# A change to a kernel

A Trainium2 kernel in raw Bass. Each change is traced through the code before it is run; then its result is given, and at the end why.

## The inputs

From the reference program:

~~~python
D_MODEL = 1024
BATCH = 1
SEQ = 512
DEPTH = 1
D_MIX = D_MODEL
HEAD_DIM = 64
GDN_HEADS = (D_MIX // 2) // HEAD_DIM
GDN_WIDTH = GDN_HEADS * HEAD_DIM
CONV_K = 4
CHUNK = 64
SWA_Q_HEADS = (D_MIX // 2) // HEAD_DIM
SWA_KV_HEADS = 2
SWA_GROUP = SWA_Q_HEADS // SWA_KV_HEADS
SWA_Q_WIDTH = SWA_Q_HEADS * HEAD_DIM
SWA_KV_WIDTH = SWA_KV_HEADS * HEAD_DIM
WINDOW = 128
BLOCK = 128
ROPE_THETA = 10000.0
N_GROUPS = 4
EXPERTS_PER_GROUP = 8
N_EXPERTS = N_GROUPS * EXPERTS_PER_GROUP
TOP_K = 2
D_EXPERT = D_MODEL // 4
EPS = 1e-6
IN_WIDTHS = (GDN_WIDTH, GDN_WIDTH, GDN_WIDTH, GDN_WIDTH, GDN_HEADS, GDN_HEADS,
             SWA_Q_WIDTH, SWA_KV_WIDTH, SWA_KV_WIDTH)
IN_WIDTH = sum(IN_WIDTHS)
MIX_OUT_WIDTH = GDN_WIDTH + SWA_Q_WIDTH
HEAD_DIM_2 = 128
HEADS_PER_GROUP = 4
DILATED_GROUPS = ((128, 1), (512, 4), (2048, 16))
N_GROUPS_2 = 3
N_ATTN_HEADS = N_GROUPS_2 * HEADS_PER_GROUP
ATTN_QKV_WIDTH = N_ATTN_HEADS * HEAD_DIM_2
BAND_BLOCK = 128
LRU_WIDTH = D_MODEL
def setup_inputs(seed=0):
    out = dict(first_inputs(seed))
    for name, value in second_inputs(seed + 1).items():
        if name != "x":
            out[name + "_2"] = value
    return out
def setup_inputs(seed=0):
    import zlib
    import numpy as np
    out = dict(_drawn_inputs(seed))
    spreads = {}
    factors = {'q_norm': 5.17,
     'k_norm': 5.405,
     'sinks': 63.76,
     'b_group': 22.529,
     'b_router': 7.832,
     'lru_b_x_2': 8.0,
     'lru_b_a_2': 8.0,
     'ffn2_norm_post_2': 3.785}
    for name, (base, spread) in spreads.items():
        noise = np.random.default_rng([zlib.crc32(name.encode()), seed]).standard_normal(out[name].shape)
        drawn = base * np.exp(spread * noise) if base else spread * noise
        out[name] = __import__('jax').numpy.asarray(drawn.astype(out[name].dtype))
    for name, factor in factors.items():
        out[name] = (out[name] * factor).astype(out[name].dtype)
    return out
~~~

## The kernel

This version passes the check below. Parts that the changes do not touch are left out, as marked.

~~~python
from contextlib import ExitStack
import numpy as np
import concourse.bass as bass
from concourse import mybir
F32 = mybir.dt.float32
F32R = mybir.dt.float32r
I32 = mybir.dt.int32
U32 = mybir.dt.uint32
BF16 = mybir.dt.bfloat16
ALU = mybir.AluOpType
ACT = mybir.ActivationFunctionType
AX_X = mybir.AxisListType.X
P = 128
T = 512
D = 1024
NT = T // P
KD = D // P
HD = 64
H = 8
NPAIR = H // 2
# ... lines 21 to 31 left out
RING = 6
SLOT = 2048
# ... lines 34 to 92 left out
def build(nc, a, const_dram, out):
    ctx = ExitStack()
    with ctx:
# ... lines 96 to 102 left out
        SUCCESSOR = {
            "d_scores": ("w_scores", 16), "d_s_taken": ("w_s_taken", 16), "d_max": ("w_max", 16),
            "d_p": ("w_p", 16), "d_p_turned": ("w_p_turned", 16), "d_pT": ("w_pT_ready", 16),
            "d_values": ("w_values", 16), "d_o_taken": ("w_o_taken", NT), "d_ps0": ("g_turned", 4 * c),
            "d_taken0": ("g_T_even", v), "d_taken1": ("g_T_odd", v), "d_v_taken": ("g_T1", v),
            "d_vT_turned": ("z_taken", 1),
# ... lines 109 to 125 stand in the diff
        }
        def before(name):
            return SUCCESSOR[name][1] if name in SUCCESSOR else 0
        def S(name):
            if name in SUCCESSOR:
                return S(SUCCESSOR[name][0])
            if name not in sems:
                sems[name] = ctx.enter_context(nc.semaphore(name))
            return sems[name]
        tally = {}
        def nxt(e, name, by=1):
            key = (str(e.engine), name)
            tally[key] = tally.get(key, before(name)) + by
            e.wait_ge(S(name), tally[key])
# ... lines 140 to 145 left out
        def con(name):
            at, n = WHERE[name]
            return K[:, at:at + n]
        ident, ones, eps = con("ident"), con("ones"), con("eps")
        one = con("one")
        ring = sb("ring", [P, RING, SLOT])
# ... lines 152 to 158 left out
        ss = sb("ss", [P, NT])
        rstd = sb("rstd", [P, NT])
        ARENA = 29900
# ... lines 162 to 167 stand in the diff
                                           ("hT_high", [P, KD * T])]:
            split[name] = ctx.enter_context(nc.sbuf_tensor(name + "_split", shape, F32R))
        bank = [ctx.enter_context(nc.psum_tensor(f"bank{i}", [P, 512], F32)) for i in range(8)]
        def region(at, width, pattern=None, base=None, **kw):
            r = (A if base is None else base)[:, at:at + width]
            return r.rearrange(pattern, **kw) if pattern else r
        hflat = hT[:, :, :].rearrange("p k t -> p (k t)")
        ROWS = {}
        at = 0
        for name, n in (("a_log", H), ("dt_bias", H), ("gdn_out_norm", HD), ("q_norm", HD), ("k_norm", HD),
                        ("sinks", H), ("b_group", N_GRP), ("b_router", N_EXP)):
# ... lines 179 to 240 left out
        def chunked(v, n):
            dims = " ".join("abcd"[:len(v.shape)])
            flat = v.rearrange(f"{dims} -> ({dims})")
# ... lines 244 to 279 left out
        def pe_small(pe):
            nxt(pe, "ident_loaded", 16)
            nxt(pe, "vectors_loaded", 16 * len(VEC1))
            pe.transpose(bank[0][:, 0:120], vec1[0:120, :], ident[0:120, 0:120]).then_inc(S("vectors_turned"), 1)
            nxt(pe, "vectors2_loaded", 16 * len(VEC2))
            pe.transpose(bank[1][:, 0:88], vec2[0:88, :], ident[0:88, 0:88]).then_inc(S("vectors_turned"), 1)
# ... lines 286 to 343 left out
        def act_ada2(act, u):
            act.wait_ge(S("slots_used"), FIRST["ada2"] + u + 1)
            act.activation(ada_row[0:1, 256 * u:256 * u + 256], bank[7][0:1, 0:256], ACT.Copy)\
               .then_inc(S("ada_taken"), 1)
        def pe_ada2_turn(pe):
# ... lines 349 to 352 left out
            mm.then_inc(S("ada_turned"), 1)
# ... lines 354 to 356 left out
        def act_norm(act, junk, scale, shift, high=None, x_new=False, mod_first=False):
# ... lines 358 to 366 left out
            for k in range(0, KD, 2):
# ... lines 368 to 370 left out
                else:
                    i = act.activation(hT[:, k, :], bank[k][:, :], ACT.Identity, bias=shift[:, k:k + 1],
                                       scale=scale[:, k:k + 1])
# ... lines 374 to 384 left out
        def dve_norm(dve, xn, scale, shift, high=None, high_number=0):
            dve_xn(dve, xn)
            dve_scale(dve, scale, shift, high, high_number)
        def dve_scale(dve, scale, shift, high=None, high_number=0):
# ... lines 389 to 429 left out
        kbG = region(12288, 2048, "p (t n) -> p t n", n=512)
        z = region(14336, 2048, "p (t n) -> p t n", n=512)
        mixed = region(16384, 4096, "p (t n) -> p t n", n=D)
# ... lines 433 to 496 left out
        def act_proj1(act):
            for m in range(NM):
# ... lines 499 to 505 left out
                act.activation(convin[:, j, 3:3 + T], bank[j][:, :], ACT.Copy).then_inc(S("conv_in"), 1)
                if m >= 2:
                    act.activation(convT[:, m - 2, :], convacc[:, j, :], ACT.Silu).then_inc(S("silu_done"), 1)
            for m in (NM - 2, NM - 1):
                nxt(act, "conv_done")
                act.activation(convT[:, m, :], convacc[:, m % 2, :], ACT.Silu).then_inc(S("silu_done"), 1)
        def dve_proj1(dve):
            dve.memset(convin[:, :, 0:3], 0.0)
            at, _ = col("conv_w", VEC1)
            for m in range(NM):
# ... lines 516 to 527 left out
                i.then_inc(S("conv_done"), 1)
# ... lines 529 to 537 left out
            i.then_inc(S("sq_taken"), 1)
# ... lines 539 to 541 left out
            dve.drain().then_inc(S("proj1_done"), 1)
        def pe_qkv(pe):
            nxt(pe, "silu_done", NM)
            for t in range(NT):
                for g in range(3):
# ... lines 547 to 551 left out
                    mm.then_inc(S("qkv_turned"), 1)
# ... lines 553 to 591 left out
        def act_swa_prep(act):
# ... lines 593 to 596 left out
            act.activation(w_r, w_ss, ACT.Sqrt, bias=eps, scale=1.0 / HD).then_inc(S("w_roots"), 1)
# ... lines 598 to 600 left out
        def dve_swa_prep(dve):
# ... lines 602 to 640 left out
            for t in range(NT):
                for heads, src in ((H, sq4[:, t]), (2, sk3[:, t, :].rearrange("p (h e) -> p h e", e=HD))):
# ... lines 643 to 646 left out
                    base = 1024 * (t % 2) + (0 if heads == H else 2048)
# ... lines 648 to 663 left out
        def pe_swa_turn(pe):
# ... lines 665 to 672 left out
            mm.then_inc(S("w_turned"), 1)
# ... lines 674 to 686 left out
        def pe_swa(pe):
# ... lines 688 to 697 left out
            def turn(u):
                n, j = UNITS[u]
                nxt(pe, "w_p")
                for i in range(2):
                    for b in range(span(n)[1] // P):
                        mm = pe.transpose(bank[4 + u % 2][:, (2 * i + b) * P:(2 * i + b + 1) * P],
                                          Pw[:, u % 2, i, b * P:(b + 1) * P], ident)
                mm.then_inc(S("w_p_turned"), 1)
            def values(u):
# ... lines 707 to 711 left out
                for i in range(2):
                    h = 2 * j + i
                    for b in range(w // P):
                        mm = pe.matmul(bank[6][:, h * HD:(h + 1) * HD], PwT[:, u % 2, i, b * P:(b + 1) * P],
                                       skv[:, n0 + b, 128 + HD * (h // 4):128 + HD * (h // 4) + HD],
# ... lines 717 to 719 left out
            nxt(pe, "w_kT")
            scores(0)
# ... lines 722 to 729 stand in the diff
            pe_ada2_turn(pe)
        def dve_swa(dve):
            mask = con("window")
            for u, (n, j) in enumerate(UNITS):
                _, w = span(n)
                c = slice(2 * u, 2 * u + 2)
# ... lines 736 to 738 left out
                for i in range(2):
                    s = dve.scalar_tensor_tensor(Pw[:, u % 2, i, 0:w], bank[2 * (u % 2) + i][:, 0:w], HD ** -0.5,
# ... lines 741 to 789 left out
        a_in, b_in = ab[:, :, 0:H], ab[:, :, H:2 * H]
        def th(at):
            return sm(at, 32, "p (t h) -> p t h", t=NT)
        g_u, g_e, g_s, g_z, g_q, g_g, g_beta, g_G, g_expG, g_kdec, g_ea = (th(216 + 32 * i) for i in range(11))
        g_dec = sm(568, 32, "p (t c j) -> p t c j", t=NT, c=2)
# ... lines 795 to 798 left out
        squares = region(0, 4096, "p (t n) -> p t n", t=NT)
        qg = region(0, 2048, "p (t n) -> p t n", t=NT)
# ... lines 801 to 809 stand in the diff
        def dve_log1p(dve, e, z_, q_, shape_out):
            dve.tensor_scalar(q_, e, 2.0, None, ALU.add)
# ... lines 812 to 827 left out
        def dve_gdn_prep(dve):
# ... lines 829 to 836 left out
            dve.scalar_tensor_tensor(g_g, g_s, -1.0, g_ea, ALU.mult, ALU.mult).then_inc(S("g_ready"), 1)
# ... lines 838 to 843 left out
            dve.tensor_tensor(g_kdec, bank[0][:, 32:64].rearrange("p (t h) -> p t h", t=NT), g_G, ALU.subtract)\
               .then_inc(S("g_G"), 1)
# ... lines 846 to 868 left out
        def act_gdn_prep(act):
# ... lines 870 to 876 left out
            act.activation(g_r, g_ss, ACT.Sqrt, bias=eps).then_inc(S("g_roots"), 1)
            nxt(act, "g_G")
            act.activation(g_expG, g_G, ACT.Exp)
            act.activation(g_kdec, g_kdec, ACT.Exp)
            for c in range(2):
                for i in range(2):
                    r = slice(64 * i, 64 * i + 64)
                    src = bank[0][r, 64 + 32 * c:96 + 32 * c].rearrange("p (t j i) -> p t j i", t=NT, i=2)
                    act.activation(g_dec[r, :, c, :], src[:, :, :, i], ACT.Exp)
            act.drain().then_inc(S("g_exps"), 1)
        def pe_gdn_prep(pe):
            nxt(pe, "g_ready")
            g = g_g.rearrange("p t h -> p (t h)")
            for i, name in enumerate(("cumsum", "chunk_all", "chunk0", "chunk1")):
# ... lines 891 to 1076 stand in the diff
            act.activation(z, z, ACT.Silu)
            nxt(act, "g_oss")
            act.activation(g_or, g_os, ACT.Sqrt, bias=eps, scale=1.0 / HD)
            act.drain().then_inc(S("g_oroot"), 1)
        def dve_gdn_end(dve):
            nxt(dve, "g_osq")
            dve.tensor_reduce(g_os, squares[:, :, 0:512].rearrange("p t (h e) -> p t h e", e=HD), AX_X, ALU.add)\
               .then_inc(S("g_oss"), 1)
            nxt(dve, "g_oroot")
# ... lines 1086 to 1249 left out
        def act_route(act):
# ... lines 1251 to 1254 left out
            act.activation(r_w2, r_m2, ACT.Exp).then_inc(S("r_wexp"), 1)
            for k in range(KD):
                nxt(act, "m_x_ps", 2 if k else 1)
                act.activation(m_xT[:, k, 0:512], bank[2 * k % 8][:, :], ACT.Copy).then_inc(S("m_x_even"), 1)
            nxt(act, "m_x_ps")
            for s in range(0, 8, 2):
                nxt(act, "r_C_turned", 2 if s else 1)
                act.activation(m_CT[:, s, :], bank[s][:, :], ACT.Copy).then_inc(S("r_CT_even"), 1)
# ... lines 1263 to 1272 left out
        def dve_route(dve):
# ... lines 1274 to 1298 left out
            dve.tensor_tensor(r_m2, r_m2, r_m1, ALU.subtract).then_inc(S("r_diff"), 1)
# ... lines 1300 to 1338 left out
            for t in range(NT):
                first, second = m_C[:, t, :], m_eq[:, t, :]
# ... lines 1341 to 1476 left out
        MORE = -(-T // CAP) - 1
# ... lines 1478 to 1480 left out
        def dve_more_list(dve):
            n = MORE * N_EXP
            flag, prefix, expert, place = (region(23096 + n * i, n, "p (e q) -> p e q", q=MORE) for i in range(4))
            sel, val = (region(23096 + 4 * n + ITEMS * n * i, ITEMS * n, "p (i j) -> p i j", j=n) for i in range(2))
            shape = [P, ITEMS, n]
            def flat(x):
                return x.rearrange("p e q -> p (e q)")
# ... lines 1488 to 1740 left out
        def act_gain(act, name, after=None):
# ... lines 1742 to 1869 left out
        def qkv_place(n, j):
            g, name, i = n // 6, n % 6 // 2, n % 2
            dst = (d_q[g], d_k[g], d_vT)[name]
            return unphased(dst[:, 2 * i + j, :], DILATIONS[g]), DILATIONS[g]
        DUNITS = [(0, n, hs, max(n - 1, 0), P if n == 0 else 2 * P) for n in range(NT) for hs in ((0, 1), (2, 3))]
# ... lines 1875 to 1882 left out
        def record(u):
            g, i, hs, k0, w = DUNITS[u]
            return comb[0][:, i, :] if g == 0 else rec[:, i, :]
        def pe_scores(pe, u):
            g, i, hs, k0, w = DUNITS[u]
# ... lines 1888 to 1893 left out
        def pe_p_turn(pe, u):
            g, i, hs, k0, w = DUNITS[u]
# ... lines 1896 to 1899 left out
        def pe_values(pe, u):
            g, i, hs, k0, w = DUNITS[u]
# ... lines 1902 to 1955 left out
        def exps(act, u):
            g, i, hs, k0, w = DUNITS[u]
# ... lines 1958 to 1963 left out
        def turned_copy(act, u):
            g, i, hs, k0, w = DUNITS[u]
# ... lines 1966 to 2038 left out
        def dve_scores(dve, u):
            g, i, hs, k0, w = DUNITS[u]
# ... lines 2041 to 2056 left out
        def dve_outputs(dve, u):
            g, i, hs, k0, w = DUNITS[u]
# ... lines 2059 to 2110 left out
        def pool_mix(pool):
            for n in range(OUT2):
                if n in SPLIT:
                    mix_low(pool, n)
                for step in (2 * n - 4, 2 * n - 3):
# ... lines 2116 to 2118 left out
                    g, i, hs, k0, w = DUNITS[u]
# ... lines 2120 to 2128 left out
                    if i == 3:
                        for b in range(4):
                            pool.wait_ge(S(f"rec_stored{b}"), (16 if g == 1 else 80) + before(f"rec_stored{b}"))
# ... lines 2132 to 2139 left out
        def dve_combine(dve):
# ... lines 2141 to 2149 left out
            dve.drain().then_inc(S("c_diff"), 1)
# ... lines 2151 to 2171 left out
            dve.drain().then_inc(S("attn_ready"), 1)
        def act_combine(act):
# ... lines 2174 to 2176 left out
            act.drain().then_inc(S("c_exp"), 1)
# ... lines 2178 to 2182 left out
        def pe_combine(pe):
# ... lines 2184 to 2187 left out
            mm.then_inc(S("attn_turned"), 1)
# ... lines 2189 to 2206 left out
        def pe_lru(pe):
            nxt(pe, "attnT_ready")
            w_lru = [mix_raw(pe, LRU + which) for which in range(2)]
            pe.wait_ge(S("l_conv"), KD + before("l_conv"))
            for m in range(KD):
# ... lines 2212 to 2221 left out
                if m < KD - 1:
                    mm.then_inc(S("l_gate_ps"), 1)
                else:
                    mm.then_inc(S("slots_used"), 1)
        def pe_attn(pe):
            for i in range(4):
                w = mix_raw(pe, ATTN + i)
                for j in range(2):
# ... lines 2230 to 2237 left out
                    if j == 0:
                        mm.then_inc(S("m_attn_ps"), 1)
                    else:
                        mm.then_inc(S("slots_used"), 1)
        def act_lru(act):
            nxt(act, "l_c")
            for m in range(KD):
# ... lines 2245 to 2251 left out
                act.drain().then_inc(S("l_gates"), 1)
                act.activation(l_t[:, m, :], l_t[:, m, :], ACT.Tanh, scale=l_c[:, m:m + 1])
            act.drain().then_inc(S("l_tanh"), 1)
        def act_roots(act):
            nxt(act, "l_mixed")
            for m in range(KD):
                act.activation(l_q[:, m, :], l_t[:, m, :], ACT.Sqrt).then_inc(S("l_sqrt"), 1)
        def act_coefficients(act):
            nxt(act, "l_abs")
            act.activation(l_e, l_z, ACT.Exp, scale=-1.0).then_inc(S("l_exp"), 1)
# ... lines 2262 to 2273 left out
        def dve_attn(dve, ms):
            for m in ms:
# ... lines 2276 to 2279 left out
                dve.tensor_tensor(g_a[:, m, :], g_a[:, m, :], bank[A_BANKS[m % 6]][:, :], ALU.mult)\
                   .then_inc(S("m_attn"), 1)
        def dve_lru(dve):
# ... lines 2283 to 2285 left out
            dve.drain().then_inc(S("l_mixed"), 1)
# ... lines 2287 to 2303 left out
            for m in range(KD):
                if m % 2 == 0:
                    dve.wait_ge(S("d_taken0"), SPLIT.index(YR + m // 2) + 1 + before("d_taken0"))
                else:
                    dve.wait_ge(S("d_taken1"), SPLIT.index(YR + m // 2) + 1 + before("d_taken1"))
                dve.tensor_tensor(l_r(m), l_r(m), l_gy[:, m, :], ALU.mult).then_inc(S("l_rec"), 1)
# ... lines 2310 to 2327 left out
        def sp_out(sp):
# ... lines 2329 to 2332 left out
            sp.wait_ge(S("out_stored"), 16 * NT + before("out_stored"))
# ... lines 2334 to 2358 left out
        def _(act):
# ... lines 2360 to 2369 left out
            act_swa_prep(act)
            act_swa_turn(act)
# ... lines 2372 to 2379 stand in the diff
            act_router_weights(act)
            nxt(act, "mod_ready")
# ... lines 2382 to 2402 left out
        def _(pe):
# ... lines 2404 to 2413 left out
            meet(pe)
            pe_swa_turn(pe)
# ... lines 2416 to 2423 stand in the diff
            pe_hT(pe)
            pe_down(pe, "w_out", 4, tokens)
# ... lines 2426 to 2442 left out
        def _(dve):
# ... lines 2444 to 2453 left out
            dve_swa_prep(dve)
            dve_swa_turn(dve)
# ... lines 2456 to 2463 stand in the diff
            dve_turned(dve)
            dve_out1(dve)
# ... lines 2466 to 2485 left out
            dve_post(dve, 0.5)
        @block.gpsimd
# ... lines 2488 to 2495 stand in the diff
            pool_ffn(pool, "ffn1")
            pool_mix(pool)
# ... lines 2498 to 2513 left out
~~~

## The check

Each version is built for the chip and then run in the instruction-level simulator with its race detector on. The run must end, and the outputs must be finite and agree with the reference within bounds. A version can fail by a data race, a semaphore race, a deadlock, NaN or inf, wrong values, a read of memory that it has not written, or a refusal by the build. The simulator fills memory that was never written with NaN and refuses most reads of bytes that still belong to an earlier tile.

## Change 1, to the kernel above

~~~diff
--- before.py
+++ after.py
@@ -109,17 +109,17 @@
             "mix_high": ("r_gmax", 1), "mix_low": ("r_gexp", 1), "mix_raw0": ("r_M", 1), "mix_raw1": ("r_ranks", 1),
             "mix_raw2": ("r_diff", 1), "x_new": ("mixed_ready", 1),
             "l_abs": ("g_abs", 1), "l_exp": ("g_exp", 1), "l_c": ("g_ss", 1), "l_scan": ("g_X", 10 * c),
-            "l_conv": ("g_Xs", 10 * c), "m_attn": ("g_w", c), "l_gate_ps": ("g_nw", c), "l_gates": ("g_v", v),
-            "l_tanh": ("g_vnew", v), "l_floor": ("g_out", v), "l_sqrt": ("g_o_taken", c), "m_attn_ps": ("g_osq", 1),
+            "l_conv": ("g_Xs", 10 * c), "m_attn": ("g_w", v), "l_gate_ps": ("g_nw", v), "l_gates": ("g_v", v),
+            "l_tanh": ("g_vnew", v), "l_floor": ("g_out", v), "l_sqrt": ("g_o_taken", v), "m_attn_ps": ("g_osq", 1),
             "l_gelu": ("g_oss", 1), "ffn1_free": ("g_Ml", 10 * c), "ffn1_gu": ("g_T", 12 * c),
-            "ffn1_sg": ("g_Y", 10 * c), "ffn2_free": ("g_state", v), "ffn2_gu": ("g_kk", c), "ffn2_sg": ("g_kq", c),
+            "ffn1_sg": ("g_Y", 10 * c), "ffn2_free": ("g_state", v), "ffn2_gu": ("g_kk", v), "ffn2_sg": ("g_kq", v),
             "f_squares": ("w_ss", 1), "f_ss": ("w_roots", 1), "f_root": ("angles", 1), "post_loaded": ("rotation", 1),
-            "c_diff": ("g_U", c), "c_exp": ("g_Grow", c), "attn_ready": ("g_oroot", 1), "attn_turned": ("w_turned", 1),
+            "c_diff": ("g_U", v), "c_exp": ("g_Grow", v), "attn_ready": ("g_oroot", 1), "attn_turned": ("w_turned", 1),
             "attnT_ready": ("w_kT", 1), "rec_ready": ("w_qk", 1),
-            "m_sigmoids": ("g_roots", 1), "l_mixed": ("g_diff", c), "l_rec": ("g_decay", c),
+            "m_sigmoids": ("g_roots", 1), "l_mixed": ("g_diff", v), "l_rec": ("g_decay", v),
             "rec_high": ("w_squares", 1),
             "rest_high": ("vectors_turned", 2), "rest_low": ("btab_ones", 1), "rest_raw0": ("ab_ps", 1),
-            "rest_raw1": ("sq_taken", 1), "rest_raw2": ("proj1_done", 1), "m_merged": ("g_G", 1), "ada_taken": ("conv_in", 12), "ada_turned": ("conv_done", 12), "ffn2_high": ("ffn1_high", 33), "ffn2_low": ("ffn1_low", 33),
+            "rest_raw1": ("sq_taken", 1), "rest_raw2": ("proj1_done", 1), "m_merged": ("g_G", 1), "ada_taken": ("conv_in", 12), "g_Tt": ("silu_done", 12), "g_Tm": ("qkv_turned", 12), "ada_turned": ("conv_done", 12), "ffn2_high": ("ffn1_high", 33), "ffn2_low": ("ffn1_low", 33),
             "ffn1_raw0": ("ada_loaded0", 16), "ffn1_raw1": ("ada_loaded1", 16), "ffn1_raw2": ("ada_loaded2", 16),
             "ffn2_raw0": ("ada_loaded3", 16), "ffn2_raw1": ("ada_loaded4", 16), "ffn2_raw2": ("ada_loaded5", 16),
             "out_stored": ("ada_loaded6", 16), "tables_loaded": ("ada_loaded7", 16), "g_exps": ("ada1_ps", 1),
@@ -162,6 +162,7 @@
         A = sb("arena", [P, ARENA])
         memory.close()
         HID = NFF * T
+        GDN_SLOT = 1
         HI_AT = 24672
         split = {}
         for name, shape in tensors[:-1] + [("hid_high", [P, HID]), ("hid_low", [P, HID]), ("between", [P, HI_AT - 2 * HID]),
@@ -722,8 +723,8 @@
             for u in range(len(UNITS)):
                 if u + 1 < len(UNITS):
                     scores(u + 1)
+                turn(u)
                 pe_ada2(pe, u)
-                turn(u)
                 if u:
                     values(u - 1)
             values(len(UNITS) - 1)
@@ -801,9 +802,16 @@
         kb = region(2048, 2048, "p (t n) -> p t n", t=NT)
         kdec = region(4096, 2048, "p (t n) -> p t n", t=NT)
         qn, kn, vb = (qkv[:, :, 512 * i:512 * i + 512] for i in range(3))
-        TT, Tm, Xs, MT = (region(1024 * i, 1024, "p (h c) -> p h c", base=hflat, c=P) for i in range(4))
-        MTl, DT, attnT, gU = (region(20544 + 1024 * i, 1024, "p (h c) -> p h c", c=P) for i in range(4))
-        kT, kbT, qT, qgT, nwT = (region(24640 + 512 * i, 512, "p (j c) -> p j c", c=P) for i in range(5))
+        N_UNIT = 2 * NT
+        unit_of = "p (j c) -> p j c"
+        TT, attnT = ([region(2048 * i + 512 * b, 512, unit_of, base=hflat, c=P) for b in range(4)] for i in range(2))
+        Tm, Xs = ([region(1024 * i + 512 * b, 512, unit_of, base=ring[:, GDN_SLOT, :], c=P) for b in range(2)]
+                  for i in range(2))
+        kT, kbT, qT, qgT, nwT = (region(20544 + 512 * i, 512, unit_of, c=P) for i in range(5))
+        MT = [region(23104 + 512 * b, 512, unit_of, c=P) for b in range(2)]
+        MTl = [region(24128 + 512 * b, 512, unit_of, c=P) for b in range(3)]
+        DT = [region(25664 + 512 * b, 512, unit_of, c=P) for b in range(2)]
+        gU = region(26688, 512, unit_of, c=P)
         vnew = region(27200, 1024, "p (c n) -> p c n", c=2)
         state = region(28224, 512, "p (j e) -> p j e", e=P)
         LEVELS = (2, 4, 8, 16, 32)
@@ -891,186 +899,290 @@
                 mm = pe.matmul(bank[0][:, 32 * i:32 * i + 32], con(name), g, start=True, stop=True)
             mm.then_inc(S("g_sums"), 1)
             nxt(pe, "g_scaled")
-        def place(h):
-            return 4 * (h % 2) + h // 2
-        def by_parity(x):
-            return x.rearrange("p (j i) -> p i j", i=2)
-        def heads(x, g):
-            return x[:, 4 * g:4 * g + 4, :].rearrange("p h c -> p (h c)")
-        def pe_gdn(pe, t):
-            if t:
-                nxt(pe, "g_state")
-            for i, x in enumerate((kn, kb, qn, qg)):
-                for j in range(NPAIR):
-                    mm = pe.transpose(bank[i][:, j * P:(j + 1) * P], x[:, t, j * P:(j + 1) * P], ident)
-                mm.then_inc(S("g_turned"), 1)
-            nxt(pe, "g_U")
-            for g in range(2):
-                mm = pe.matmul(bank[4 + g][:, :], ones, heads(gU, g), start=True, stop=True)
-            mm.then_inc(S("g_Grow"), 1)
-            nxt(pe, "g_T_even", 2)
-            nxt(pe, "g_T_odd", 2)
-            for h in range(H):
-                j, r = h // 2, slice(64 * (h % 2), 64 * (h % 2) + 64)
-                mm = pe.matmul(bank[6 + h % 2][:, j * P:(j + 1) * P], kT[r, j, :], kbT[r, j, :],
+        def flat(x):
+            return x.rearrange("p j c -> p (j c)")
+        def parity(x, t, g):
+            return x[:, t, :].rearrange("p (j i) -> p i j", i=2)[:, g, :].unsqueeze(2).broadcast_to([P, NPAIR, P])
+        def four(x):
+            return x.unsqueeze(1).broadcast_to([P, NPAIR, P])
+        TURN, GROW, KQ, X1, L0, WAIT_W = 0, 2, 3, 4, 5, 10
+        N_STEP = 6 * (NT - 1) + 17
+        def phase(u, s):
+            return s - (6 * (u // 2) + 2 * (u % 2))
+        def units(s, first, last):
+            return [u for u in reversed(range(N_UNIT)) if first <= phase(u, s) <= last]
+        def unit_at(s, p):
+            found = units(s, p, p)
+            return found[0] if found else None
+        def b_step(s):
+            n = s - 13
+            t, k = n // 6, n % 6
+            return (t, k) if n >= -2 and 0 <= t < NT and k < 4 else None
+        def w_step(s):
+            n = s - 11
+            t, g = n // 6, n % 6
+            return 2 * t + g if n >= 0 and g < 2 and t < NT else None
+        XAT, T_AT, TURN_AT, ODD_AT, TM_AT = {}, {}, {}, {}, {}
+        for s in range(N_STEP):
+            for u in units(s, X1, L0 + 4):
+                T_AT[u, phase(u, s) - X1] = len(T_AT) + 1
+            for u in units(s, L0, L0 + 4):
+                XAT[u, phase(u, s) - L0] = len(XAT) + 1
+            for u in units(s, L0 + 1, L0 + 4):
+                TM_AT[u, phase(u, s) - L0] = len(TM_AT) + 1
+            w = w_step(s)
+            if w is not None and w % 2 == 0:
+                TURN_AT[w // 2, "qg"] = len(TURN_AT) + 1
+                ODD_AT[w // 2, "qg"] = len(ODD_AT) + 1
+            for u in units(s, TURN, TURN + 1):
+                if u % 2 == 0:
+                    for name in (("kn", "kb"), ("qn",))[phase(u, s)]:
+                        TURN_AT[u // 2, name] = len(TURN_AT) + 1
+                    if phase(u, s) == TURN:
+                        ODD_AT[u // 2, "kb"] = len(ODD_AT) + 1
+        def bank_a(u):
+            return bank[2 * (u % 3)]
+        def bank_b(u):
+            return bank[2 * (u % 3) + 1]
+        def pe_turn_gdn(pe, dst, x, t):
+            for j in range(NPAIR):
+                mm = pe.transpose(dst[:, j * P:(j + 1) * P], x[:, t, j * P:(j + 1) * P], ident)
+            mm.then_inc(S("g_turned"), 1)
+        def pe_values_gdn(pe, t, c):
+            rc = slice(64 * c, 64 * c + 64)
+            if c == 0:
+                pe.wait_ge(S("g_T_odd"), ODD_AT[t, "qg"])
+                pe.wait_ge(S("g_nw"), 2 * t + 2)
+            if 2 * t + c:
+                pe.wait_ge(S("g_state"), 2 * t + c)
+            for j in range(NPAIR):
+                pe.matmul(bank[6][rc, j * P:(j + 1) * P], nwT[:, j, rc], state[:, j, :], start=True, stop=False)
+                for i in range(2):
+                    h = 2 * j + i
+                    mm = pe.matmul(bank[6][rc, h * HD:(h + 1) * HD], TT[(2 * t + i) % 4][:, j, rc],
+                                   vb[:, t, h * HD:(h + 1) * HD], start=False, stop=(i == 1))
+            mm.then_inc(S("g_v"), 1)
+        def pe_out_gdn(pe, t, c):
+            rc = slice(64 * c, 64 * c + 64)
+            pe.wait_ge(S("g_vnew"), 2 * t + c + 1)
+            for j in range(NPAIR):
+                pe.matmul(bank[7][rc, j * P:(j + 1) * P], qgT[:, j, rc], state[:, j, :], start=True, stop=False)
+                for i in range(2):
+                    h = 2 * j + i
+                    pe.matmul(bank[7][rc, h * HD:(h + 1) * HD], attnT[(2 * t + i) % 4][:, j, rc],
+                              vnew[:, c, h * HD:(h + 1) * HD], start=False, stop=(i == 1))
+            for j in range(NPAIR):
+                mm = pe.matmul(bank[6][:, j * P:(j + 1) * P], kdec[:, t, j * P:(j + 1) * P],
+                               vnew[:, c, j * P:(j + 1) * P], start=True, stop=True)
+            mm.then_inc(S("g_out"), 1)
+        def pe_w_gdn(pe, u):
+            t, g = u // 2, u % 2
+            r = slice(64 * g, 64 * g + 64)
+            if g == 0:
+                if t:
+                    pe.wait_ge(S("g_o_taken"), 2 * t)
+                    pe.wait_ge(S("g_state"), 2 * t)
+                pe_turn_gdn(pe, bank[6], qg, t)
+            else:
+                pe.wait_ge(S("g_nw"), 2 * t + 1)
+            pe.wait_ge(S("g_T"), T_AT[u, 5])
+            for j in range(NPAIR):
+                h = 2 * j + g
+                mm = pe.matmul(bank[7][r, j * P:(j + 1) * P], kbG[:, t, h * HD:(h + 1) * HD], TT[u % 4][:, j, :],
                                start=True, stop=True)
-            mm.then_inc(S("g_kk"), 1)
-            for h in range(H):
-                j, r = h // 2, slice(64 * (h % 2), 64 * (h % 2) + 64)
-                mm = pe.matmul(bank[h % 2][:, j * P:(j + 1) * P], kT[r, j, :], qT[r, j, :],
-                               start=True, stop=True)
-            mm.then_inc(S("g_kq"), 1)
-            for g in range(2):
-                nxt(pe, "g_T1")
-                for h in range(4 * g, 4 * g + 4):
-                    mm = pe.matmul(bank[2 + g][:, (h % 4) * P:(h % 4 + 1) * P], MTl[:, h, :], ident,
-                                   start=True, stop=True)
-                mm.then_inc(S("g_X1"), 1)
-            for lv in LEVELS:
-                last = lv == LEVELS[-1]
-                for g in range(2):
-                    nxt(pe, "g_Ml")
-                    nxt(pe, "g_T")
-                    for h in range(4 * g, 4 * g + 4):
-                        mm = pe.matmul(bank[g][:, (h % 4) * P:(h % 4 + 1) * P], MTl[:, h, :], Tm[:, h, :],
+            mm.then_inc(S("g_w"), 1)
+        def pe_gdn(pe):
+            for s in range(N_STEP):
+                b = b_step(s)
+                if b is not None:
+                    (pe_values_gdn, pe_out_gdn)[b[1] % 2](pe, b[0], b[1] // 2)
+                w = w_step(s)
+                if w is not None:
+                    pe_w_gdn(pe, w)
+                for u in units(s, L0 + 1, L0 + 4):
+                    pe.wait_ge(S("g_T"), T_AT[u, phase(u, s) - L0])
+                    for j in range(NPAIR):
+                        mm = pe.transpose(bank_a(u)[:, j * P:(j + 1) * P], TT[u % 4][:, j, :], ident)
+                    mm.then_inc(S("g_Tt"), 1)
+                for u in units(s, TURN, X1):
+                    p, t, g = phase(u, s), u // 2, u % 2
+                    r = slice(64 * g, 64 * g + 64)
+                    if u >= 3 and p == (0, GROW)[g]:
+                        pe.wait_ge(S("g_T"), T_AT[u - 3, 5])
+                    if p == TURN and g == 0:
+                        pe_turn_gdn(pe, bank_a(u), kn, t)
+                        pe_turn_gdn(pe, bank_b(u), kb, t)
+                    if p == TURN + 1 and g == 0:
+                        pe.wait_ge(S("g_T_even"), 2 * t + 1)
+                        pe_turn_gdn(pe, bank_a(u), qn, t)
+                    if p == GROW:
+                        pe.wait_ge(S("g_T_even"), 2 * t + 2)
+                        pe.wait_ge(S("g_T_odd"), ODD_AT[t, "kb"])
+                        for j in range(NPAIR):
+                            mm = pe.matmul(bank_b(u)[:, j * P:(j + 1) * P], kT[r, j, :], kbT[r, j, :],
+                                           start=True, stop=True)
+                        mm.then_inc(S("g_kk"), 1)
+                        pe.wait_ge(S("g_U"), u + 1)
+                        pe.matmul(bank_a(u)[:, :], ones, flat(gU), start=True, stop=True).then_inc(S("g_Grow"), 1)
+                    if p == KQ:
+                        pe.wait_ge(S("g_diff"), u + 1)
+                        for j in range(NPAIR):
+                            mm = pe.matmul(bank_a(u)[:, j * P:(j + 1) * P], kT[r, j, :], qT[r, j, :],
+                                           start=True, stop=True)
+                        mm.then_inc(S("g_kq"), 1)
+                    if p == X1:
+                        pe.wait_ge(S("g_T1"), u + 1)
+                        for j in range(NPAIR):
+                            mm = pe.matmul(bank_b(u)[:, j * P:(j + 1) * P], MTl[u % 3][:, j, :], ident,
+                                           start=True, stop=True)
+                        mm.then_inc(S("g_X1"), 1)
+                for u in units(s, L0, L0 + 4):
+                    lv = phase(u, s) - L0
+                    pe.wait_ge(S("g_Ml"), XAT[u, lv])
+                    if lv:
+                        pe.wait_ge(S("g_Tm"), TM_AT[u, lv] + before("g_Tm"))
+                    else:
+                        pe.wait_ge(S("g_T"), T_AT[u, lv])
+                    for j in range(NPAIR):
+                        mm = pe.matmul(bank_a(u)[:, j * P:(j + 1) * P], MTl[u % 3][:, j, :], Tm[u % 2][:, j, :],
                                        start=True, stop=True)
                     mm.then_inc(S("g_X"), 1)
-                for g in range(2):
-                    nxt(pe, "g_Xs")
-                    for h in range(4 * g, 4 * g + 4):
-                        mm = pe.matmul(bank[4 + g][:, (h % 4) * P:(h % 4 + 1) * P], Xs[:, h, :], TT[:, h, :],
+                for u in units(s, L0, L0 + 4):
+                    lv = phase(u, s) - L0
+                    pe.wait_ge(S("g_Xs"), XAT[u, lv])
+                    for j in range(NPAIR):
+                        mm = pe.matmul(bank_b(u)[:, j * P:(j + 1) * P], Xs[u % 2][:, j, :], TT[u % 4][:, j, :],
                                        start=True, stop=True)
-                    if not last:
-                        for h in range(4 * g, 4 * g + 4):
-                            mm = pe.matmul(bank[2 + g][:, (h % 4) * P:(h % 4 + 1) * P], TT[:, h, :], Xs[:, h, :],
-                                           start=True, stop=True)
                     mm.then_inc(S("g_Y"), 1)
-            nxt(pe, "g_T", 2)
-            for h in range(H):
-                j, r = h // 2, slice(64 * (h % 2), 64 * (h % 2) + 64)
-                mm = pe.matmul(bank[1][r, j * P:(j + 1) * P], kbG[:, t, h * HD:(h + 1) * HD], TT[:, place(h), :],
-                               start=True, stop=True)
-            mm.then_inc(S("g_w"), 1)
-            nxt(pe, "g_nw")
-            for c in range(2):
-                rc = slice(64 * c, 64 * c + 64)
-                if c:
-                    nxt(pe, "g_state")
-                for j in range(NPAIR):
-                    dst = bank[6][rc, j * P:(j + 1) * P]
-                    pe.matmul(dst, nwT[:, j, rc], state[:, j, :], start=True, stop=False)
+            pe.wait_ge(S("g_o_taken"), N_UNIT)
+        def act_gdn(act):
+            for s in range(N_STEP):
+                b = b_step(s)
+                if b is not None:
+                    t, c = b[0], b[1] // 2
+                    rc = slice(64 * c, 64 * c + 64)
+                    if b[1] % 2 == 0:
+                        act.wait_ge(S("g_v"), 2 * t + c + 1)
+                        act.activation(vnew[rc, c, :], bank[6][rc, :], ACT.Copy).then_inc(S("g_vnew"), 1)
+                    else:
+                        act.wait_ge(S("g_out"), 2 * t + c + 1)
+                        act.activation(mixed[rc, t, 0:512], bank[7][rc, :], ACT.Copy).then_inc(S("g_o_taken"), 1)
+                w = w_step(s)
+                if w is not None:
+                    t, g = w // 2, w % 2
+                    r = slice(64 * g, 64 * g + 64)
+                    act.wait_ge(S("g_w"), w + 1)
+                    if t:
+                        act.wait_ge(S("g_v"), 2 * t)
+                    act.activation(nwT[r].rearrange("p j c -> p (j c)"), bank[7][r, :], ACT.Copy, scale=-1.0)\
+                       .then_inc(S("g_nw"), 1)
+                for u in units(s, L0 + 1, L0 + 4):
+                    act.wait_ge(S("g_Tt"), TM_AT[u, phase(u, s) - L0] + before("g_Tt"))
+                    act.activation(flat(Tm[u % 2]), bank_a(u)[:, :], ACT.Copy).then_inc(S("g_Tm"), 1)
+                for u in units(s, TURN, GROW):
+                    p, t = phase(u, s), u // 2
+                    if p < GROW and u % 2 == 0:
+                        act.wait_ge(S("g_turned"), TURN_AT[t, ("kn", "qn")[p]])
+                        if t:
+                            act.wait_ge(S("g_kq"), 2 * t)
+                        act.activation(flat((kT, qT)[p]), bank_a(u)[:, :], ACT.Copy).then_inc(S("g_T_even"), 1)
+                    if p == GROW:
+                        act.wait_ge(S("g_diff"), u + 1)
+                        act.activation(DT[u % 2], DT[u % 2], ACT.Exp).then_inc(S("g_decay"), 1)
+                for u in units(s, L0, L0 + 4):
+                    lv = phase(u, s) - L0
+                    act.wait_ge(S("g_X"), XAT[u, lv])
+                    if lv == 0 and u >= 2:
+                        act.wait_ge(S("g_Y"), XAT[u - 2, 4])
+                    act.activation(flat(Xs[u % 2]), bank_a(u)[:, :], ACT.Copy).then_inc(S("g_Xs"), 1)
+        def pool_gdn(pool):
+            nxt(pool, "g_ready")
+            for s in range(N_STEP):
+                for u in units(s, X1, L0 + 3):
+                    n = phase(u, s) - X1
+                    if n == 0:
+                        pool.wait_ge(S("g_MT"), u + 1)
+                        pool.wait_ge(S("g_X1"), u + 1)
+                    else:
+                        pool.wait_ge(S("g_X"), XAT[u, n - 1])
+                    pool.tensor_tensor(MTl[u % 3], MT[u % 2], four(con(f"level{LEVELS[n]}")), ALU.mult)\
+                        .then_inc(S("g_Ml"), 1)
+                for u in units(s, 0, 1):
+                    if phase(u, s) == 1:
+                        if u:
+                            pool.wait_ge(S("g_Grow"), u)
+                        pool.tensor_tensor(gU, four(con("cumsum")), parity(g_g, u // 2, u % 2), ALU.mult)\
+                            .then_inc(S("g_U"), 1)
+        def dve_gdn(dve):
+            for s in range(N_STEP):
+                b = b_step(s)
+                if b is not None and b[1] % 2 == 1:
+                    t, c = b[0], b[1] // 2
+                    dve.wait_ge(S("g_out"), 2 * t + c + 1)
                     for i in range(2):
-                        h = 2 * j + i
-                        mm = pe.matmul(bank[6][rc, h * HD:(h + 1) * HD], TT[:, place(h), rc],
-                                       vb[:, t, h * HD:(h + 1) * HD], start=False, stop=(i == 1))
-                mm.then_inc(S("g_v"), 1)
-                nxt(pe, "g_vnew")
-                for j in range(NPAIR):
-                    pe.matmul(bank[7][rc, j * P:(j + 1) * P], qgT[:, j, rc], state[:, j, :], start=True, stop=False)
+                        r = slice(64 * i, 64 * i + 64)
+                        dve.tensor_tensor(state[r, :, r], state[r, :, r],
+                                          g_dec[r, t, c, :].unsqueeze(2).broadcast_to([64, NPAIR, HD]), ALU.mult)
+                    dve.drain()
                     for i in range(2):
-                        h = 2 * j + i
-                        pe.matmul(bank[7][rc, h * HD:(h + 1) * HD], attnT[:, place(h), rc],
-                                  vnew[:, c, h * HD:(h + 1) * HD], start=False, stop=(i == 1))
-                for j in range(NPAIR):
-                    mm = pe.matmul(bank[0][:, j * P:(j + 1) * P], kdec[:, t, j * P:(j + 1) * P],
-                                   vnew[:, c, j * P:(j + 1) * P], start=True, stop=True)
-                mm.then_inc(S("g_out"), 1)
-            nxt(pe, "g_o_taken")
-        def act_gdn(act, t):
-            for i, dst in enumerate((kT, kbT, qT, qgT)):
-                nxt(act, "g_turned")
-                if i % 2 == 0:
-                    act.activation(dst.rearrange("p j c -> p (j c)"), bank[i][:, :], ACT.Copy)\
-                       .then_inc(S("g_T_even"), 1)
-            nxt(act, "g_diff")
-            act.activation(DT, DT, ACT.Exp).then_inc(S("g_decay"), 1)
-            for lv in LEVELS:
-                for g in range(2):
-                    nxt(act, "g_X")
-                    act.activation(heads(Xs, g), bank[g][:, :], ACT.Copy).then_inc(S("g_Xs"), 1)
-            nxt(act, "g_w")
-            act.activation(nwT.rearrange("p j c -> p (j c)"), bank[1][:, :], ACT.Copy, scale=-1.0)\
-               .then_inc(S("g_nw"), 1)
-            for c in range(2):
-                rc = slice(64 * c, 64 * c + 64)
-                nxt(act, "g_v")
-                act.activation(vnew[rc, c, :], bank[6][rc, :], ACT.Copy).then_inc(S("g_vnew"), 1)
-            nxt(act, "g_out", 2)
-            act.activation(mixed[:, t, 0:512], bank[7][:, :], ACT.Copy).then_inc(S("g_o_taken"), 1)
-        def pool_gdn(pool, t):
-            if t:
-                pool.wait_ge(S("g_out"), 2 * t)
-            else:
-                nxt(pool, "g_ready")
-            for g in range(2):
-                four = [P, NPAIR, P]
-                i = pool.tensor_tensor(gU[:, 4 * g:4 * g + 4, :], con("cumsum").unsqueeze(1).broadcast_to(four),
-                                       by_parity(g_g[:, t, :])[:, g, :].unsqueeze(2).broadcast_to(four), ALU.mult)
-            i.then_inc(S("g_U"), 1)
-            nxt(pool, "g_MT")
-            nxt(pool, "g_X1", 2)
-            for n, lv in enumerate(LEVELS):
-                for g in range(2):
-                    if n:
-                        nxt(pool, "g_X")
-                    pool.tensor_tensor(MTl[:, 4 * g:4 * g + 4, :], MT[:, 4 * g:4 * g + 4, :],
-                                       con(f"level{lv}").unsqueeze(1).broadcast_to([P, 4, P]), ALU.mult)\
-                        .then_inc(S("g_Ml"), 1)
-            nxt(pool, "g_X", 2)
-        def dve_gdn(dve, t):
-            for i, dst in enumerate((kT, kbT, qT, qgT)):
-                nxt(dve, "g_turned")
-                if i % 2 == 1:
-                    dve.tensor_copy(dst.rearrange("p j c -> p (j c)"), bank[i][:, :]).then_inc(S("g_T_odd"), 1)
-            nxt(dve, "g_Grow")
-            for g in range(2):
-                dve.tensor_tensor(DT[:, 4 * g:4 * g + 4, :], bank[4 + g][:, :].rearrange("p (h c) -> p h c", c=P),
-                                  by_parity(g_G[:, t, :])[:, g, :].unsqueeze(2).broadcast_to([P, 4, P]), ALU.subtract)
-            dve.drain()
-            dve.tensor_scalar(DT, DT, 0.0, None, ALU.min).then_inc(S("g_diff"), 1)
-            nxt(dve, "g_decay")
-            dve.tensor_tensor(DT, DT, con("cumsum").unsqueeze(1).broadcast_to([P, H, P]), ALU.mult)
-            dve.drain()
-            nxt(dve, "g_kk")
-            for g in range(2):
-                dve.tensor_tensor(heads(MT, g), bank[6 + g][:, :], heads(DT, g), ALU.mult)
-            dve.drain().then_inc(S("g_MT"), 1)
-            nxt(dve, "g_kq")
-            for g in range(2):
-                four = [P, 4, P]
-                hs = slice(4 * g, 4 * g + 4)
-                dve.tensor_tensor(MTl[:, hs, :], MT[:, hs, :], con("level1").unsqueeze(1).broadcast_to(four), ALU.mult)
-                dve.drain()
-                dve.tensor_tensor(TT[:, hs, :], ident.unsqueeze(1).broadcast_to(four), MTl[:, hs, :],
-                                  ALU.subtract).then_inc(S("g_T1"), 1)
-            for g in range(2):
-                dve.tensor_tensor(heads(attnT, g), bank[g][:, :], heads(DT, g), ALU.mult)
-            for g in range(2):
-                nxt(dve, "g_X1")
-                dve.drain()
-                dve.tensor_tensor(Tm[:, 4 * g:4 * g + 4, :], ident.unsqueeze(1).broadcast_to([P, 4, P]),
-                                  bank[2 + g][:, :].rearrange("p (h c) -> p h c", c=P), ALU.subtract)\
-                   .then_inc(S("g_T"), 1)
-            for lv in LEVELS:
-                for g in range(2):
-                    nxt(dve, "g_Y")
+                        r = slice(64 * i, 64 * i + 64)
+                        dve.tensor_tensor(state[r, :, r], state[r, :, r],
+                                          bank[6][r, :].rearrange("p (j e) -> p j e", e=P)[:, :, r], ALU.add)
+                    dve.drain().then_inc(S("g_state"), 1)
+                w = w_step(s)
+                if w is not None and w % 2 == 0:
+                    t = w // 2
+                    dve.wait_ge(S("g_turned"), TURN_AT[t, "qg"])
+                    if t:
+                        dve.wait_ge(S("g_out"), 2 * t)
+                    dve.tensor_copy(flat(qgT), bank[6][:, :]).then_inc(S("g_T_odd"), 1)
+                for u in units(s, TURN, X1):
+                    p, t, g = phase(u, s), u // 2, u % 2
+                    d, m, ml, tt = DT[u % 2], MT[u % 2], MTl[u % 3], TT[u % 4]
+                    if p == TURN and g == 0:
+                        dve.wait_ge(S("g_turned"), TURN_AT[t, "kb"])
+                        if t:
+                            dve.wait_ge(S("g_kk"), 2 * t)
+                        dve.tensor_copy(flat(kbT), bank_b(u)[:, :]).then_inc(S("g_T_odd"), 1)
+                    if p == GROW:
+                        dve.wait_ge(S("g_Grow"), u + 1)
+                        dve.tensor_tensor(d, bank_a(u)[:, :].rearrange("p (j c) -> p j c", c=P), parity(g_G, t, g),
+                                          ALU.subtract)
+                        dve.drain()
+                        dve.tensor_scalar(d, d, 0.0, None, ALU.min).then_inc(S("g_diff"), 1)
+                    if p == KQ:
+                        dve.wait_ge(S("g_decay"), u + 1)
+                        dve.tensor_tensor(d, d, four(con("cumsum")), ALU.mult)
+                        dve.drain()
+                        dve.wait_ge(S("g_kk"), u + 1)
+                        if u >= 2:
+                            dve.wait_ge(S("g_Ml"), XAT[u - 2, 4])
+                        dve.tensor_tensor(flat(m), bank_b(u)[:, :], flat(d), ALU.mult)
+                        dve.drain().then_inc(S("g_MT"), 1)
+                        if u >= 3:
+                            dve.wait_ge(S("g_X"), XAT[u - 3, 4])
+                        dve.tensor_tensor(ml, m, four(con("level1")), ALU.mult)
+                        dve.drain()
+                        if t >= 2:
+                            dve.wait_ge(S("g_v"), 2 * t - 2)
+                        dve.tensor_tensor(tt, four(ident), ml, ALU.subtract).then_inc(S("g_T1"), 1)
+                    if p == X1:
+                        dve.wait_ge(S("g_kq"), u + 1)
+                        if t >= 2:
+                            dve.wait_ge(S("g_out"), 2 * t - 2)
+                        dve.tensor_tensor(flat(attnT[u % 4]), bank_a(u)[:, :], flat(d), ALU.mult)
+                        dve.wait_ge(S("g_X1"), u + 1)
+                        if u >= 2:
+                            dve.wait_ge(S("g_X"), XAT[u - 2, 4])
+                        dve.drain()
+                        dve.tensor_tensor(Tm[u % 2], four(ident), bank_b(u)[:, :].rearrange("p (j c) -> p j c", c=P),
+                                          ALU.subtract).then_inc(S("g_T"), 1)
+                for u in units(s, L0, L0 + 4):
+                    lv = phase(u, s) - L0
+                    dve.wait_ge(S("g_Y"), XAT[u, lv])
                     dve.drain()
-                    i = dve.tensor_tensor(heads(TT, g), heads(TT, g), bank[4 + g][:, :], ALU.subtract)
-                    if lv != LEVELS[-1]:
-                        i = dve.tensor_tensor(heads(Tm, g), heads(Tm, g), bank[2 + g][:, :], ALU.subtract)
-                    i.then_inc(S("g_T"), 1)
-            for c in range(2):
-                nxt(dve, "g_out")
-                for i in range(2):
-                    r = slice(64 * i, 64 * i + 64)
-                    dve.tensor_tensor(state[r, :, r], state[r, :, r],
-                                      g_dec[r, t, c, :].unsqueeze(2).broadcast_to([64, NPAIR, HD]), ALU.mult)
-                dve.drain()
-                for i in range(2):
-                    r = slice(64 * i, 64 * i + 64)
-                    dve.tensor_tensor(state[r, :, r], state[r, :, r],
-                                      bank[0][r, :].rearrange("p (j e) -> p j e", e=P)[:, :, r], ALU.add)
-                dve.drain().then_inc(S("g_state"), 1)
+                    dve.tensor_tensor(flat(TT[u % 4]), flat(TT[u % 4]), bank_b(u)[:, :], ALU.subtract)\
+                       .then_inc(S("g_T"), 1)
         def act_gdn_end(act):
             act.drain()
             act.activation(squares[:, :, 0:512], mixed[:, :, 0:512], ACT.Square).then_inc(S("g_osq"), 1)
@@ -2372,8 +2484,7 @@
             act_swa(act)
             meet(act)
             act_gdn_prep(act)
-            for t in range(NT):
-                act_gdn(act, t)
+            act_gdn(act)
             act_gdn_end(act)
             act_turned(act)
             meet(act)
@@ -2416,8 +2527,7 @@
             pe_swa(pe)
             meet(pe)
             pe_gdn_prep(pe)
-            for t in range(NT):
-                pe_gdn(pe, t)
+            pe_gdn(pe)
             pe_gate(pe, diag1, 0)
             nxt(pe, "gate_taken")
             pe_turn(pe, mixed, ("mixed_ready",))
@@ -2456,8 +2566,7 @@
             dve_swa(dve)
             meet(dve)
             dve_gdn_prep(dve)
-            for t in range(NT):
-                dve_gdn(dve, t)
+            dve_gdn(dve)
             dve_gate(dve, diag1, 16)
             dve_gate_row(dve, gate1, 0)
             dve_gdn_end(dve)
@@ -2488,8 +2597,7 @@
         def _(pool):
             meet(pool)
             meet(pool)
-            for t in range(NT):
-                pool_gdn(pool, t)
+            pool_gdn(pool)
             meet(pool)
             pool_route(pool)
             meet(pool)
~~~

### Trace

1. The hunks in order.
 - SUCCESSOR: ten bases go from `c` to `v` (g_w, g_nw, g_o_taken, g_kk, g_kq, g_U, g_Grow, g_diff, g_decay among them). `g_Tt` follows `silu_done` at 12 and `g_Tm` follows `qkv_turned` at 12.
 - `GDN_SLOT = 1`.
 - `pe_swa`: `turn(u)` moves ahead of `pe_ada2(pe, u)`.
 - Buffers: TT and attnT get four 512-wide slots in hflat. Tm and Xs get two each in ring slot 1. The rest is laid out again from 20544.
 - GDN functions: rewritten as a 35-step pipeline over 8 units, with banks 0-5 in threes and banks 6 and 7 for the tail.
 - Call sites: one call each in place of the loop over t.

2. Do the bases match the new counts? With c = 4 and v = 8:
 - U, Grow, diff, decay, kk, kq, T1, X1, w, nw, v, vnew, out, state and o_taken each rise 8 times.
 - g_turned is 4 per t = 16. g_T_even and g_T_odd are 2 per t = 8.
 - g_Ml, g_X, g_Xs and g_Y are 5×8 = 40. g_T is 6×8 = 48 = 12c.
 - g_MT rises from 4 to 8, but it is no predecessor in the dictionary, all of which is printed.
 - silu_done ends at NM = 12 and qkv_turned at NT×3 = 12, and neither has another successor. Every base agrees.

3. Space. kT to nwT fill 20544-23104, MT ends at 24128, MTl at 25664, DT at 26688, gU at 27200, where vnew starts. The old block covered the same 20544-27200. Tm and Xs fill exactly 2048 = SLOT, and TT with attnT fill hflat 0-4096, as before.

4. Schedule. Units start at 0, 2, 6, 8, 12, 14, 18, 20. Since w is s = 11+6t+g, unit 0 (last level at s=9) is used at 11 and unit 1 (last level at 11) at 12. The tail of t=0 runs at s=13..16, and that of t=3 at 31..34, with N_STEP = 35. Nothing is cut off.

5. Do the table positions match issue order? DVE raises g_T at phase 4 in its first loop and at phases 5-9 in its second. `units` yields larger u first, which means smaller phase first, so one list gives the same order. Pool's g_Ml at step s covers phases 4..8, the units that PE's X treats at step s+1 in the same order. TURN_AT and ODD_AT put qg first within a step, as PE and DVE do. These agree.

6. Banks 0-5. u and u+3 share a pair. Unit 3 first writes at s=10, after `pe.wait_ge(S("g_T"), T_AT[u - 3, 5])`; unit 4 turns at 12 under the same wait on unit 1. Within a unit:
 - qn waits for g_T_even 2t+1.
 - Grow waits for 2t+2, kk for the odd kb copy, kq for g_diff, X1 for g_T1.
 - X at level 0 waits for g_T, which follows a drain after the attnT read. Later levels wait for g_Tm, hence for ACT's read of the transpose.
 - Each Tt waits for g_T of the previous level, which follows Y and therefore the Xs copy of bank_a.

 No engine pair meets in one bank.

7. Banks 6 and 7. For t=1 the qg turn waits for g_o_taken 2 and g_state 2. w of g=1 waits for g_nw 2t+1, so ACT's read of the other half is over. Values c=0 wait for the qg copy and g_nw 2t+2; c=1 waits for g_state 2t+1, the DVE read of bank 6. `out` waits for g_vnew before overwriting bank 6. ACT's read of bank 7 rows 0-63 is over before PE writes 64-127: `out` of c=1 waits for g_vnew 2t+2, which ACT posts after its c=0 read. The start flags clear only finished column groups.

8. Rotating SBUF buffers.
 - Tm of u waits for g_X of u-2 at level 4, and Xs for g_Y of u-2.
 - MT waits for g_Ml of u-2, MTl[u%3] for g_X of u-3.
 - TT[u%4] waits for g_v 2t-2, which is exactly the second values of t-2; attnT for g_out 2t-2.
 - kT and qT wait for g_kq 2t, kbT for g_kk 2t, qgT for g_out 2t, nwT for g_v 2t, gU for g_Grow u.

 Same-engine DVE read-after-write has drains: between the two DT steps, around MT and ml, before each TT subtract, and in the state update.

9. Is there a wait cycle? At s=10 PE takes unit 3's Grow (g_T of unit 0 from s=9, g_U 4 from Pool's s=9), then unit 2's X1, then the levels. ACT copies Tm before waiting for g_diff, and DVE's g_diff needs only g_Grow from PE. Pool at s waits for X of step s, and PE's X needs Ml of s-1. At s=15, DVE's TT for unit 4 needs g_v 2, which PE issues first in step 15 after g_state 1 from DVE's step 14. At s=34 only the last tail item remains. No cycle appears.

10. Mathematics. X1 gives MTlᵀ, so Tm = I − MTlᵀ = TTᵀ. The old update subtracted TTᵀXs = Yᵀ, keeping Tm = TTᵀ; a transpose of the new TT gives the same matrix.

11. The end. PE waits for g_o_taken 8 but not for g_state 8, while DVE may still read bank 6. `dve_gate(dve, diag1, 16)` follows on DVE and makes what `pe_gate` consumes; its wait is left out. ACT has waited for g_out 8 before `squares` overwrites kdec. Pool no longer waits for the last g_X, but its next line is `meet(pool)`.

12. Removed names `place`, `heads` and `by_parity`: the later printed `place` and `heads` are local. The new build-level loop variables meet only local uses in print.

13. The `pe_swa` reorder. turn(u) waits for w_p and writes bank 4+u%2; ada2 writes bank 7. A cycle would need ACT to take ada2(u) before it lets w_p(u) go. The body of `act_swa` is left out, so this stays open.

14. Ring slot 1. Does a load of later weights land there during the recurrence? `pe_down(pe, "w_out", 4, tokens)` suggests four of six slots in use next, leaving two free, and slot 1 would have to be one of them. The loader is left out and unchanged, so no printed line shows a fault or excludes one.

15. Weighing: counts, order, rotation and banks all close. The riskiest new access is Tm/Xs in `ring[:, GDN_SLOT, :]`; its WAR between units closes at the g_X and g_Y waits, but its clearance from weight loads rests on unprinted lines. The forecast is a pass, with a data race on that slot as the main alternative and a hang from the reorder next.

Verdict before the run: it passes the check (chance of passing: 77 in 100).

### Result

The version passed the check. It also gave the right result on a Trainium2 chip.

## Why change 1 passed

A near version deadlocked:

~~~text
DeadlockException: Deadlock detected!
simulate(): machine quiescent with 49 timeline(s) still parked — deadlock:
  core 0 I-10924: parked on SemWait { wait: SyncWait { sync_type: semaphore, id: 185, ant_name: Some("g_out"), wait_mode: sem_ge_imm, wait_value: Some(2), wait_reg: None }, receive_overhead_ns: 7 }
  core 0 I-12774: parked on SemWait { wait: SyncWait { sync_type: semaphore, id: 235, ant_name: Some("g_X1"), wait_mode: sem_ge_imm, wait_value: Some(5), wait_reg: None }, receive_overhead_ns: 35 }
[cut]
~~~

From that version to this one (the hunks that bear on the fault; 2 others are left out):

~~~diff
--- before.py
+++ after.py
@@ -994,9 +994,4 @@
         def pe_gdn(pe):
             for s in range(N_STEP):
-                for u in units(s, L0 + 1, L0 + 4):
-                    pe.wait_ge(S("g_T"), T_AT[u, phase(u, s) - L0])
-                    for j in range(NPAIR):
-                        mm = pe.transpose(bank_a(u)[:, j * P:(j + 1) * P], TT[u % 4][:, j, :], ident)
-                    mm.then_inc(S("g_Tt"), 1)
                 b = b_step(s)
                 if b is not None:
@@ -1005,4 +1000,9 @@
                 if w is not None:
                     pe_w_gdn(pe, w)
+                for u in units(s, L0 + 1, L0 + 4):
+                    pe.wait_ge(S("g_T"), T_AT[u, phase(u, s) - L0])
+                    for j in range(NPAIR):
+                        mm = pe.transpose(bank_a(u)[:, j * P:(j + 1) * P], TT[u % 4][:, j, :], ident)
+                    mm.then_inc(S("g_Tt"), 1)
                 for u in units(s, TURN, X1):
                     p, t, g = phase(u, s), u // 2, u % 2
@@ -1167,9 +1167,9 @@
                             dve.wait_ge(S("g_v"), 2 * t - 2)
                         dve.tensor_tensor(tt, four(ident), ml, ALU.subtract).then_inc(S("g_T1"), 1)
+                    if p == X1:
                         dve.wait_ge(S("g_kq"), u + 1)
                         if t >= 2:
                             dve.wait_ge(S("g_out"), 2 * t - 2)
                         dve.tensor_tensor(flat(attnT[u % 4]), bank_a(u)[:, :], flat(d), ALU.mult)
-                    if p == X1:
                         dve.wait_ge(S("g_X1"), u + 1)
                         if u >= 2:
~~~

The weakest place is step 15/16, where work on t=2 meets the tail of t=0. `dve.wait_ge(S("g_out"), 2 * t - 2)` asks for g_out 2 when t=2. PE posts the second g_out in `pe_out_gdn` at s=16.

In the near version unit 4 (start 12) ran that wait in the KQ block at s=15, before DVE's level updates of s=15. PE at s=16 began with the Tt transposes, whose `pe.wait_ge(S("g_T"), ...)` needs exactly those updates, and only then reached `pe_out_gdn`. DVE waited for PE and PE for DVE.

The message fits: the g_out wait at value 2 is DVE's; the line does not name the engine. The g_X1 wait at value 5 is unit 4's X1, likely Pool's, since PE never reached it. The PE wait itself is not among the printed lines.

Here two edits open the cycle. PE issues `b_step` work before Tt, and the g_out wait sits under `if p == X1:`, at s=16, where DVE's own tail already needs g_out 2. The g_vnew 2 that PE's out needs comes from ACT's s=15. Either edit alone likely suffices (not run). The rule is the code's: each engine's waits in program order must form no cycle.

The trace in hindsight. The forecast was right. Step 9 decided it, but it traced g_v 2 at s=15 and not the neighbouring wait that matters, g_out 2 for unit 4 at s=16; "No cycle appears" is true, though that wait was left unchecked.

Step 1 is false: "ten bases go from `c` to `v`". The diff changes nine: g_w, g_nw, g_o_taken, g_kk, g_kq, g_U, g_Grow, g_diff, g_decay.

Step 11 is false: "`squares` overwrites kdec". `squares` is region 0-4096, which holds qg and kb; kdec is 4096-6144.

Step 12 is loose: the printed `heads` is local, but it stands in `dve_swa_prep`, before the removed `def heads`, not later.

Steps 2 (values of c and v), 11 (`dve_gate`), 13 (`act_swa`) and 14 (slot loads) lean on left-out lines, and step 14's slot count is a guess. The pass settles the `turn` reorder and slot 1 for this run.

To carry over. When per-tile loops become one software pipeline across engines, check each buffer-reuse wait against the step in which its producer posts, and confirm that the producer reaches that post without needing anything the waiting engine issues later.
